# A change to a kernel

A Trainium2 kernel in raw Bass. Each change is traced through the code before it is run; then its result is given, and at the end why.

## The inputs

From the reference program:

~~~python
D_MODEL = 1024
BATCH = 1
SEQ = 2048
DEPTH = 1
CTX_LEN = 256
GRID_W = 64
D_MIX = D_MODEL
D_MLSTM = D_MIX // 2
D_HYENA = D_MIX - D_MLSTM
MLSTM_HEADS = 4
MLSTM_HEAD_DIM = D_MLSTM // MLSTM_HEADS
MLSTM_CHUNK = 64
N_GATES = 4 * MLSTM_HEADS
SHORT_CONV = 3
HYENA_ORDER = 2
FILTER_BANDS = 8
FILTER_EMB = 1 + 2 * FILTER_BANDS
FILTER_HIDDEN = 64
DECAY_TARGET = 1e-2
FAST_DECAY_PCT = 0.3
SLOW_DECAY_PCT = 1.5
MIN_DECAY = math.log(DECAY_TARGET) / SLOW_DECAY_PCT
MAX_DECAY = math.log(DECAY_TARGET) / FAST_DECAY_PCT
RMS_EPS = 1e-6
SPLIT_SIZES = [2 * D_MLSTM, D_MLSTM, D_MLSTM, D_MLSTM, N_GATES, (HYENA_ORDER + 1) * D_HYENA, D_HYENA]
D_IN = sum(SPLIT_SIZES)
kernel_name = "hybrid_mlstm_hyena_prefix_dit"
~~~

The reference program's inputs, by name, type and shape:

~~~text
x: float32 [1, 2048, 1024]
c: float32 [1, 1024]
ctx: float32 [1, 256, 1024]
c_ctx: float32 [1024]
w_mod: float32 [1, 1024, 3072]
b_mod: float32 [1, 3072]
pre_gain: float32 [1, 1024]
post_gain: float32 [1, 1024]
w_in: float32 [1, 1024, 4624]
b_gates: float32 [1, 16]
conv_qk_w: float32 [1, 3, 1024]
conv_qk_b: float32 [1, 1024]
mh_gain: float32 [1, 512]
hy_conv_w: float32 [1, 3, 1536]
hy_conv_b: float32 [1, 1536]
filt_w1: float32 [1, 17, 64]
filt_b1: float32 [1, 64]
filt_freq: float32 [1, 2, 64]
filt_w2: float32 [1, 64, 64]
filt_b2: float32 [1, 64]
filt_w3: float32 [1, 64, 1024]
filt_bias: float32 [1, 2, 512]
w_out: float32 [1, 1024, 1024]
~~~

## The kernel

This version passes the check below. Parts that the changes do not touch are left out, as marked.

~~~python
from collections import namedtuple
from contextlib import ExitStack
import math
import numpy as np
import concourse.bass as bass
from concourse import mybir
from concourse.alu_op_type import AluOpType as ALU
ACT = mybir.ActivationFunctionType
AX = mybir.AxisListType
F32 = mybir.dt.float32
F32R = mybir.dt.float32r
P = 128
D = 1024
KD = D // P
T_LAT, T_CTX = 2048, 256
T_ALL = T_CTX + T_LAT
NT_CTX, NT_LAT = T_CTX // P, T_LAT // P
NT = NT_CTX + NT_LAT
# ... lines 19 to 21 left out
CH = 512
EPS = 1e-6
SLOT = 256
N_SLOTS = 18
TILE = 512
HID = 64
HALF_T = T_LAT // 2
MAGIC = 12582912.0
TWO_PI_A = 6.28125
# ... lines 31 to 40 stand in the diff
    sb = lambda name, shape, dt=F32: ctx.enter_context(nc.sbuf_tensor(name, shape, dt))
    ps = lambda name, shape, dt=F32: ctx.enter_context(nc.psum_tensor(name, shape, dt))
    return sb, ps
def spread(src):
    return src.partition_broadcast(P)
def wait_count(engine, sem, g, per, const):
    if not isinstance(g, int):
        engine.wait_ge(sem, g * per + const)
    elif per * g + const > 0:
        engine.wait_ge(sem, per * g + const)
# ... lines 51 to 53 left out
EDGE = 2
# ... lines 55 to 57 left out
K_TILES, V_TILES, B_TILES, A_TILES = 20, NT + EDGE, 16, NT_LAT + EDGE
# ... lines 59 to 77 left out
class Opening:
    def __init__(self, nc, ctx, base):
        sem = sem_maker(nc, ctx)
        at = lambda name, shape, offset, dt=F32: nc.alloc_sbuf_tensor_at(name, shape, dt, offset=base + offset)
# ... lines 82 to 87 left out
        self.xin = at("xin", [P, T_LAT], X_AT)
        self.group_in = sem("group_in")
        self.bias_in = sem("bias_in_h")
        self.x_in = sem("x_in")
# ... lines 92 to 100 left out
    def load_x(self, sp, s, block_row):
        sp.dma_start(self.xin[:, :], s["hy"][block_row]).then_inc(self.x_in, 16)
def project(nc, d, s, svec, ident, hidden, opening):
    with ExitStack() as ctx:
        sb, ps = mem_makers(nc, ctx)
        sem = sem_maker(nc, ctx)
        stage = sb("stage", [P, 3, KD, SLOT])
        w_hi = sb("w_hi", [P, 2, KD, SLOT], F32R)
        w_lo = sb("w_lo", [P, 2, KD, SLOT], F32R)
        with nc.sbuf_tensor("mods", [P, N_MOD - 3, KD, SLOT], F32) as mods:
# ... lines 111 to 132 left out
        whole = work[:, 0:2 * TILE]
# ... lines 134 to 151 left out
        rows = [work[:, 0:D], work[:, D:2 * D]] + \
            [stage[:, 2, :, :].rearrange("p k n -> p (k n)")[:, i * D:(i + 1) * D] for i in range(2)]
        bank = [ps(f"bank{i}", [P, TILE]) for i in range(8)]
# ... lines 155 to 179 left out
        bank_free = sem("bank_free")
# ... lines 181 to 215 left out
        def _(sp):
            def load_x(j):
                src = d["ctx"][j * P:(j + 1) * P, :] if j < NT_CTX else d["x"][(j - NT_CTX) * P:(j - NT_CTX + 1) * P, :]
                sp.dma_start(rows[row_of(j)], src).then_inc(x_loaded[row_of(j)], 16)
# ... lines 220 to 229 left out
            for par in range(2):
                sp.wait_ge(mod_used, par + 1)
                sp.dma_start(stage[:, par, :, :], d["w_in"][par]).then_inc(w_loaded[par], 16)
# ... lines 233 to 238 left out
            def load_after(item, par):
                sp.wait_ge(w_hi_ready, item + 1)
                sp.wait_ge(w_lo_ready, item + 1)
                sp.dma_start(stage[:, par, :, :], d["w_in"][item + 1]).then_inc(w_loaded[par], 16)
            sp.wait_ge(w_hi_ready, 1)
            sp.wait_ge(w_lo_ready, 1)
            sp.dma_start(stage[:, 0, :, 0:P], d["w_gate"]).then_inc(w_loaded[0], 16)
# ... lines 246 to 254 left out
            def load_gate(c):
                if c:
                    sp.wait_ge(gate_step, KD * c)
                else:
                    sp.wait_ge(xt_ready, NT)
                sp.dma_start(stage_g, d["w_mod"][N_MOD + c]).then_inc(gate_in, 16)
            def row_transfers(n):
# ... lines 262 to 297 left out
                if n == ROWS_OUT:
                    sp.wait_ge(dve_row, 13)
                    sp.wait_ge(act_row, 6)
                    for dr in range(2):
                        sp.dma_start(s["rows"][dr], mrow[:, dr, :]).then_inc(rows_out, 16)
# ... lines 303 to 358 left out
            for m in range(B_TILES):
# ... lines 360 to 366 left out
                if m == 8:
                    for slot in range(4):
                        sp.wait_ge(stored[slot], 16 * len(range(slot, O0, 4)))
                    sp.wait_ge(tile_ready, Z0 + B_TILES // 2)
# ... lines 371 to 376 left out
        def _(pe):
            def turn(j):
# ... lines 379 to 465 left out
            with pe.Fori(0, 4) as g:
                for half in range(2):
                    weights(2 * g + (5 + half))
                    for m in range(8):
                        b, j = divmod(m, 4)
                        m += 8 * half
                        pe.wait_ge(bank_free, B_TILES * g + (Q0 + m - 3))
                        channels_tile((Q0 + m) % 4, (5 + half) % 2, b * P, *LAT_T[j])
            def hidden_sums(layer):
                for j in range(2):
                    cut = slice(j * TILE, (j + 1) * TILE)
                    w, src = (fw2[:, :], hidden[:, cut]) if layer else (fw1[:, :], feats[:, cut])
                    pe.matmul(bank[4 + j][:, :], w, src, start=True, stop=True).then_inc(hid_sum, 1)
# ... lines 479 to 500 left out
        def _(act):
# ... lines 502 to 518 left out
            def high(j):
                act.wait_ge(ht_act, j + 1)
                act.wait_ge(ht_dve, j + 1)
                act.copy(h_hi[:, :, bass.ts(j, P)], ht[j % 2]).then_inc(hi_ready, 1)
            def split(item, par, loads, done_tiles, width=SLOT):
# ... lines 524 to 526 left out
                act.copy(w_hi[:, par, :, 0:width], stage[:, par, :, 0:width]).then_inc(w_hi_ready, 1)
            def begin(n, slot, turn):
                act.wait_ge(tile_ready, n + 1)
                if not (isinstance(turn, int) and turn == 0):
                    act.wait_ge(stored[slot], 16 * turn)
# ... lines 532 to 535 left out
            def conv_begin(n, slot, turn, c, r, width, blk):
# ... lines 537 to 539 left out
                act.copy(raw[r][:, 0:width], bank[slot][:, 0:width]).then_inc(raw_ready, 1)
# ... lines 541 to 550 left out
            def take_mod(row):
# ... lines 552 to 554 left out
                act.copy(modrow[row % 2], bank[row][0:2, :]).then_inc(mod_rows, 1)
# ... lines 556 to 610 left out
            for i, (t, c0, width) in enumerate(pair_steps(NT)):
# ... lines 612 to 618 left out
                if n == TAKE_COLS:
                    act.wait_ge(rows_turned, 1)
                    act.wait_ge(gate_sum, 4)
                    act.copy(cols, bank[5][:, 0:6 * HC]).then_inc(cols_ready, 1)
# ... lines 623 to 651 left out
            for m in range(B_TILES):
# ... lines 653 to 656 left out
                if m == 9:
                    act.wait_ge(hid_ready, 4)
                    act.wait_ge(w_lo_ready, 19)
                    for e in range(2):
                        high = slice(e * HALF_P, (e + 1) * HALF_P)
                        act.copy(opening.layer[high, e, :], hidden[high, :]).then_inc(opening.layer_hi, 1)
                    act.wait_ge(opening.group_in, 32)
                    act.copy(opening.w3_hi[:, :], opening.w3[:, :]).then_inc(opening.w3_high, 1)
        @block.gpsimd
        def _(pool):
# ... lines 667 to 692 left out
        def _(dve):
# ... lines 694 to 755 left out
            for n in range(K_TILES + 1):
# ... lines 757 to 760 left out
                if n:
                    m, _, width = k_tile(n - 1)
# ... lines 763 to 895 left out
class Early:
    def __init__(self, nc, ctx, base):
        sem = sem_maker(nc, ctx)
        at = lambda name, shape, offset: nc.alloc_sbuf_tensor_at(name, shape, F32, offset=base + offset)
# ... lines 900 to 926 left out
        for half in range(2):
# ... lines 928 to 934 left out
def mixer(nc, d, s, out, ident, early):
    with ExitStack() as ctx:
        sb, ps = mem_makers(nc, ctx)
# ... lines 938 to 960 left out
        late = nc.alloc_sbuf_tensor_at("late", [P, 6 * D], F32, offset=early.raw_offset)
# ... lines 962 to 999 left out
        x_in = [sem(f"xo_in{i}") for i in range(2)]
# ... lines 1001 to 1045 left out
        def _(sp):
# ... lines 1047 to 1080 left out
            def load_x(n):
                b = n % 2
                if n < 2:
                    sp.wait_ge(wo_low_m, HEADS)
                sp.dma_start(x[:, b], d["x"][bass.ts(lat(n), P), :]).then_inc(x_in[b], 16)
# ... lines 1086 to 1089 left out
            for c in range(SLOTS, NT):
                load_kv(c)
                if c == 5:
                    sp.wait_ge(early.y_out, 16 * GROUPS)
# ... lines 1094 to 1119 left out
        def _(pool):
# ... lines 1121 to 1140 left out
            def scale_q(n, dr):
# ... lines 1142 to 1145 left out
                pool.tensor_tensor(w, w, qT[:, kv_slot(n)], ALU.mult).then_inc(q_scaled, 1)
            def gates(n):
# ... lines 1148 to 1150 left out
                pool.tensor_tensor(og[:, b], h, og[:, b], ALU.mult).then_inc(gated, 1)
                pool.wait_ge(gated, n + 1)
                pool.tensor_tensor(zg[:, b], og[:, b], zg[:, b], ALU.mult).then_inc(zz_ready, 1)
# ... lines 1154 to 1195 left out
        def _(pe):
# ... lines 1197 to 1298 left out
        def _(act):
# ... lines 1300 to 1308 left out
            def take_backward(c):
                slot = {0: NT_LAT - 1, 1: NT_LAT}.get(c, c - 3)
                act.wait_ge(ub_ready, backward_done(c))
                act.copy(CB[:, slot].rearrange("p (a b) v -> p a b v", a=2), psN[:, 1]).then_inc(ub_taken, 1)
# ... lines 1313 to 1315 left out
            def high_wo(k):
                act.wait_ge(early.wo_in, 48)
                if k < HEADS:
                    if k == 0:
                        act.wait_ge(early.y_out, 16 * GROUPS)
# ... lines 1321 to 1323 left out
                else:
                    act.copy(w_hi[:, k, :], raw[:, k, :]).then_inc(wo_high, 1)
# ... lines 1326 to 1360 left out
            def high_hyena(n):
# ... lines 1362 to 1364 left out
                act.copy(y_hi[:, HEADS:KD, :], yh[:, n % 2]).then_inc(yh_hi, 1)
            def high_mlstm(n):
# ... lines 1367 to 1369 left out
                act.copy(y_hi[:, 0:HEADS, :], psY[:, :, :]).then_inc(ym_hi, 1)
# ... lines 1371 to 1404 left out
        def _(dve):
# ... lines 1406 to 1427 left out
            def low_wo(k):
                dve.wait_ge(wo_high, k + 1)
                dve.scalar_tensor_tensor(w_lo[:, k, :], raw[:, k, :], gains[:, k:k + 1],
                                         w_hi[:, k, :].bitcast(F32), ALU.mult, ALU.subtract).then_inc(wo_low_m, 1)
# ... lines 1432 to 1451 left out
            def heads_out(n):
# ... lines 1453 to 1460 left out
                dve.scalar_tensor_tensor(dn, size, -1.0, floor, ALU.mult, ALU.max).then_inc(den_step, 1)
# ... lines 1462 to 1466 left out
                dve.tensor_tensor(h.rearrange("p (a b) v -> p a b v", a=2), psN[:, 0, :, :, 0:DH],
                                  dn[:, 0].unsqueeze(3).to_broadcast([P, 2, 2, DH]), ALU.mult).then_inc(h_step, 1)
# ... lines 1469 to 1499 left out
            def gate_out(n):
# ... lines 1501 to 1505 left out
                for c in range(2):
                    cut = slice(c * TILE, (c + 1) * TILE)
                    dve.wait_ge(squared, 2 * n + c + 1)
                    dve.tensor_tensor(z[:, b, cut], acc[:, c, :], gate[:, cut], ALU.mult).then_inc(z_ready, 1)
            def residual(n):
# ... lines 1511 to 1513 left out
                dve.wait_ge(x_in[b], 16 * (n // 2) + 16)
# ... lines 1515 to 1532 left out
                    gate_out(n - 2)
                if n >= 2:
                    residual(n - 2)
GROUPS = CH // P
# ... lines 1537 to 1542 stand in the diff
BANKS = 8
def inner_pairs(u, norm):
    tiles = []
    for t in range(Q_TILES):
        tiles += [(u, "inverse", t)] if u != "P" else []
        tiles += [(u, "f_inner", t)]
        tiles += [(u, "norm", norm)] if norm is not None and t == NORM_AFTER else []
# ... lines 1550 to 1560 stand in the diff
def filter_rows_tiles(u):
# ... lines 1562 to 1569 stand in the diff
        tiles += inner_and_outer(o) + filter_rows_tiles(o)
        tiles += in_time_tiles(o) if ahead and o == 0 else []
        tiles += inner_pairs(o, 0 if ahead else None)
# ... lines 1573 to 1588 stand in the diff
    if stage in ("in_time", "x_inner", "back"):
        return "dve"
    if stage in ("x_outer", "turn", "x_rows", "f_inner") and t % 2:
        return "dve"
    return "act"
Place = namedtuple("Place", "nth bank taken_by count before")
OPENING = opening_tiles()
GROUP = unit_tiles(0, True) + unit_tiles(1, True)
TAIL = unit_tiles(0, False) + unit_tiles(1, False)
# ... lines 1598 to 1600 left out
def placed(tiles, start, earlier):
    places, free, counts = {}, dict(earlier), {"act": 0, "dve": 0}
    for i, tile in enumerate(tiles):
        e, bank = taker(tile), (start + i) % BANKS
# ... lines 1605 to 1608 left out
IN_OPENING, LEFT = placed(OPENING, -FILLED_FIRST, {})
IN_GROUP, LEFT_BY_GROUP = placed(GROUP, 0, LEFT)
IN_TAIL, _ = placed(TAIL, 0, LEFT)
assert LEFT == LEFT_BY_GROUP
def hyena(nc, d, s, ident, hidden, opening, early):
    with ExitStack() as ctx:
        sb, ps = mem_makers(nc, ctx)
        sem = sem_maker(nc, ctx)
        layer, w3, w3_hi, w3_lo = opening.layer, opening.w3, opening.w3_hi, opening.w3_lo
        fb, window, xin = opening.fb, opening.window, opening.xin
        sb("layer_h", [P, LAYER_BYTES // 4])
        ones = sb("ones_h", [P, P])
# ... lines 1621 to 1630 stand in the diff
        Bf = sb("Bf", [P, NQ, 8, N2])
        A2f = sb("A2f", [P, NQ, P])
        assert nc.sbuf_base == early.raw_offset + HANDED_BYTES - X_AT
        x2 = sb("x2", [P, T_LAT])
        tables = sb("tables", [P, 2, NQ, P])
        H = sb("H", [P, 2, NQ, P])
        spectrum = sb("spectrum", [P, NQ, P])
        zh = sb("zh", [P, T_LAT])
        nat = sb("nat", [P, N2, P])
# ... lines 1640 to 1653 stand in the diff
        const_in = sem("const_in_h")
        const_set = sem("const_set_h")
        group_in, x_in = opening.group_in, opening.x_in
        gates_in = sem("gates_in")
        spread_in = [sem(f"spread_in{t}") for t in range(Q_TILES)]
        layer_lo, w3_high, w3_low = opening.layer_lo, opening.w3_high, opening.w3_low
        square_part = sem("square_part")
        summed = sem("tile_summed")
        taken = {"act": sem("taken_act"), "dve": sem("taken_dve")}
# ... lines 1663 to 1667 left out
        f_ready = sem("f_ready")
# ... lines 1669 to 1672 left out
            return tile[0] == "P" or isinstance(g, int) and g == 0
# ... lines 1674 to 1677 left out
        def wait_filled(engine, g, tile):
            if in_opening(g, tile):
                engine.wait_ge(summed, IN_OPENING[tile].nth)
            else:
                wait_count(engine, summed, g, len(GROUP), FILLED_FIRST + place(g, tile).nth)
            return place(g, tile).bank
        def wait_taken(engine, g, tile, groups_ago=0):
            at = IN_GROUP[tile] if groups_ago else place(g, tile)
            e = at.taken_by
            if in_opening(g, tile):
                engine.wait_ge(taken[e], at.count)
            else:
                wait_count(engine, taken[e], g, TAKEN[e], FIRST[e] + at.count - groups_ago * TAKEN[e])
        def wait_all_taken(engine, g, u, stage, tiles):
            for t in (tiles - 2, tiles - 1):
                wait_taken(engine, g, (u, stage, t))
        def wait_bank(g, tile):
            at = place(g, tile)
            if at.before:
                e, n = at.before
                if in_opening(g, tile):
                    nc.tensor.wait_ge(taken[e], n)
                else:
                    wait_count(nc.tensor, taken[e], g, TAKEN[e], FIRST[e] + n)
            return at.bank
        @block.sync
        def _(sp):
# ... lines 1705 to 1711 stand in the diff
            sp.wait_ge(w3_low, 1)
# ... lines 1713 to 1720 stand in the diff
                    for part in range(2):
                        src = spectrum[part * HALF_P:(part + 1) * HALF_P, 4 * t:4 * t + 4, :]
# ... lines 1723 to 1733 stand in the diff
                        opening.load_third(sp, d, g + 1)
# ... lines 1735 to 1742 stand in the diff
                wait_taken(sp, g, (1, "back", F_TILES - 1))
                sp.dma_start(s["y"][:, :, g, :].rearrange("c p t -> p c t"),
                             x2[:, :].rearrange("p (c t) -> p c t", t=P)).then_inc(y_out, 16)
                if ahead:
# ... lines 1747 to 1749 left out
            with sp.Fori(1, GROUPS - 1) as g:
# ... lines 1751 to 1753 left out
        def _(pool):
# ... lines 1755 to 1761 left out
            def body(g):
                add_crossed(g, 0)
                wait_count(pool, gates_in, g, 32, 32)
                pool.tensor_tensor(x2[:, :], x2[:, :], zh[:, :], ALU.mult).then_inc(gated, 1)
# ... lines 1766 to 1769 left out
            body(GROUPS - 1)
        @block.tensor
        def _(pe):
            def outer_tile(g, tile, src, t):
                dst = by_k1[wait_bank(g, tile)]
                for i in range(2):
# ... lines 1776 to 1787 stand in the diff
                    mm = pe.transpose(dst[:, i, :], src[:, 4 * t + i, :, :].rearrange("p a n -> p (a n)"), ident[:, :])
                mm.then_inc(summed, 1)
            def in_time(g, u):
                for t in range(W_TILES):
                    dst = bank[wait_bank(g, (u, "in_time", t))]
# ... lines 1793 to 1797 left out
                    mm.then_inc(summed, 1)
            def norm(g, u, order, unit):
                wait_count(pe, n2_summed, g, 2, unit)
                pe.matmul(bank[wait_bank(g, (u, "norm", order))][:, 0:P], ones[:, :], sums[:, :],
                          start=True, stop=True).then_inc(summed, 1)
            def filter_rows(g, u):
                wait_all_taken(pe, g, u, "f_outer", S_TILES)
                for t in range(Q_TILES):
                    to_rows(g, (u, "f_rows", t), Bf, t)
            def inner_tile(g, u, stage, rows, src, t):
                wait_taken(pe, g, (u, rows, t))
                dst = by_four[wait_bank(g, (u, stage, t))]
                for i in range(4):
                    mm = pe.matmul(dst[:, i, :], tables[:, 0, 4 * t + i, :], src[:, 4 * t + i, :], start=True, stop=True)
                mm.then_inc(summed, 1)
            def inverse(g, o, t):
                wait_count(pe, added, g, 2 * Q_TILES, o * Q_TILES + t + 1)
                dst = by_four[wait_bank(g, (o, "inverse", t))]
                for i in range(4):
# ... lines 1817 to 1835 stand in the diff
                    to_rows(g, (o, "x_rows", t), B, t)
            pe.wait_ge(layer_lo, 2)
# ... lines 1838 to 1844 stand in the diff
                if n % 4 == 0:
                    pe.wait_ge(square_part, n // 4 + 1)
# ... lines 1847 to 1853 stand in the diff
            norm(0, "P", 1, 1)
            filter_rows(0, "P")
            pe.wait_ge(filter_in, 16)
# ... lines 1857 to 1879 stand in the diff
                        in_time(g, o)
                    for t in range(Q_TILES):
                        inverse(g, o, t)
                        inner_tile(g, o, "f_inner", "f_rows", A2f, t)
                        if ahead and t == NORM_AFTER:
                            norm(g, o, 0, o + 2)
                else:
                    for t in range(Q_TILES):
                        inner_tile(g, o, "x_inner", "x_rows", A2, t)
# ... lines 1889 to 1917 stand in the diff
            body(0, True)
            with pe.Fori(1, GROUPS - 1) as g:
                body(g, True)
            body(GROUPS - 1, False)
        def outer_view(dst, t):
# ... lines 1923 to 1933 stand in the diff
                wait_count(act, group_in, g, 32, 32 * loads)
                act.copy(w3_hi[:, :], w3[:, :]).then_inc(w3_high, 1)
            def square(g, u, order, buffer):
                wait_taken(act, g, ("P" if u == "P" else 0, "in_time", W_TILES - 1))
                act.activation(buffer, f[:, order], ACT.Square).then_inc(squared, 1)
            def root(g, u, order):
                src = bank[wait_filled(act, g, (u, "norm", order))]
                act.activation(total[:, :], src[:, 0:P], ACT.Sqrt, bias=guard[:, 0:1]).then_inc(taken["act"], 1)
            def take_turned(g, u, dst):
                for t in range(0, F_TILES, 2):
                    take(g, (u, "turn", t), dst[:, 4 * t:4 * t + 4])
            def take_signal_rows(g, o):
                for t in range(0, Q_TILES, 2):
                    take(g, (o, "x_rows", t), A2[:, 4 * t:4 * t + 4])
# ... lines 1948 to 1956 left out
                for t in (2 * i, 2 * i + 1):
                    wait_taken(act, 0, ("P", "in_time", t))
                cut = slice(4 * i, 4 * i + 4)
                act.activation(in_Bf[:, cut], f[:, 0, cut], ACT.Square).then_inc(square_part, 1)
# ... lines 1961 to 1988 stand in the diff
                if ahead:
                    square(g, o, o, in_Bf)
                for t in range(Q_TILES):
                    take_inverse(g, o, t)
                    if more:
# ... lines 1994 to 2002 stand in the diff
            body(0, True)
            with act.Fori(1, GROUPS - 1) as g:
                body(g, True)
            body(GROUPS - 1, False)
        @block.vector
        def _(dve):
            def take(g, tile, dst):
                src = by_four[wait_filled(dve, g, tile)]
                dve.tensor_copy(dst, src).then_inc(taken["dve"], 1)
            def take_outer(g, u, stage, dst, tiles=range(1, S_TILES, 2)):
                for t in tiles:
                    src = by_k1[wait_filled(dve, g, (u, stage, t))]
                    dve.tensor_copy(outer_view(dst, t), src).then_inc(taken["dve"], 1)
            def take_turned(g, u, dst):
                for t in range(1, F_TILES, 2):
                    take(g, (u, "turn", t), dst[:, 4 * t:4 * t + 4])
            def take_signal_rows(g, o):
                for t in range(1, Q_TILES, 2):
                    take(g, (o, "x_rows", t), A2[:, 4 * t:4 * t + 4])
# ... lines 2022 to 2024 left out
            def weigh(g, u, loads):
                wait_count(dve, group_in, g, 32, 32 * loads)
                for t in range(W_TILES):
                    src = by_order[wait_filled(dve, g, (u, "in_time", t))]
                    at = slice(2 * t, 2 * t + 2)
                    dve.tensor_tensor(f[:, :, at, :].rearrange("p o n c -> p n o c"), src,
                                      window[:, at, :].unsqueeze(2).to_broadcast([P, 2, 2, P]),
                                      ALU.mult).then_inc(taken["dve"], 1)
# ... lines 2033 to 2039 left out
            def scale(g, order, unit):
# ... lines 2041 to 2047 left out
                wait_count(dve, opening.bias_in, g, 16, 16 if unit < 2 else 32)
                row = f[P // 2:P // 2 + 1, order, 0, :]
                dve.tensor_tensor(row, row, fb[P // 2:P // 2 + 1, order, :], ALU.add).then_inc(f_ready, 1)
# ... lines 2051 to 2055 left out
            take_outer(0, 0, "x_outer", B, (1,))
            scale(0, 0, 0)
            take_outer(0, 0, "x_outer", B, (3, 5, 7))
            sum_squares(0, 1, in_A2f)
            invert(0, "P", 1)
            scale(0, 1, 1)
# ... lines 2062 to 2068 stand in the diff
                if t >= 2:
                    wait_count(dve, added, g, 2 * Q_TILES, o * Q_TILES + t - 1)
                src, at = by_four[wait_filled(dve, g, (o, "x_inner", t))], slice(4 * t, 4 * t + 4)
                re, im = slice(0, HALF_P), slice(HALF_P, P)
                dve.tensor_tensor(prod[:, at, :], src, H[:, 0, at, :], ALU.mult)
                dve.tensor_tensor(crossed[im, t % 2], src[re], H[re, 1, at, :], ALU.mult)
                dve.scalar_tensor_tensor(crossed[re, t % 2], src[im], -1.0, H[im, 1, at, :], ALU.mult, ALU.mult)\
# ... lines 2076 to 2086 stand in the diff
                    if o == 0:
                        if not (isinstance(g, int) and g == 0):
                            low_w3(g, 2)
                        weigh(g, 0, 2)
                    sum_squares(g, o + 2, in_Bf)
                if more:
                    take_spectrum(g, o, 1)
                    take_spectrum(g, o, 3)
                if ahead:
                    invert(g, o, 0)
                if more:
                    take_spectrum(g, o, 5)
                if ahead:
                    scale(g, o, o + 2)
# ... lines 2101 to 2116 stand in the diff
            body(0, True)
            with dve.Fori(1, GROUPS - 1) as g:
                body(g, True)
            body(GROUPS - 1, False)
def build(nc, d, out, stages=("project", "hyena", "output")):
# ... lines 2122 to 2129 left out
    with ExitStack() as ctx:
        svec = ctx.enter_context(nc.sbuf_tensor("svec", [P, KD, 2], F32))
        ident = ctx.enter_context(nc.sbuf_tensor("ident", [P, P], F32))
        with nc.sbuf_tensor("hidden", [P, HALF_T], F32) as hidden:
            handed = nc.sbuf_base
            opening, early = Opening(nc, ctx, handed), Early(nc, ctx, handed)
            project(nc, d, s, svec, ident, hidden, opening)
            if "hyena" in stages:
                hyena(nc, d, s, ident, hidden, opening, early)
        if "output" in stages:
            mixer(nc, d, s, out, ident, early)
# ... lines 2141 to 2167 stand in the diff
    f = np.float32
    pos = np.arange(T_LAT, dtype=f)
    bands = np.arange(1, 9, dtype=f)
    ang = f(2.0 * math.pi / T_LAT) * pos[:, None] * bands[None, :]
    feats = np.concatenate([(pos / f(T_LAT))[:, None], np.sin(ang), np.cos(ang)], -1).astype(f)
# ... lines 2173 to 2184 left out
def lay_out(a):
# ... lines 2186 to 2188 left out
    qk, v, o, zm, g, hy, zh = np.split(w, cuts[:-1], axis=1)
# ... lines 2190 to 2194 left out
    for kind in range(4):
        at = slice(32 * kind, 32 * kind + HEADS)
# ... lines 2197 to 2204 left out
    outer, tables, back = dft_tables()
    feats, window = filter_tables()
    row = np.arange(P)
    before = row[:, None] <= row[None, :]
# ... lines 2209 to 2238 left out
~~~

## The check

Each version is built for the chip and then run in the instruction-level simulator with its race detector on. The run must end, and the outputs must be finite and agree with the reference within bounds. A version can fail by a data race, a semaphore race, a deadlock, NaN or inf, wrong values, a read of memory that it has not written, or a refusal by the build. The simulator fills memory that was never written with NaN and refuses most reads of bytes that still belong to an earlier tile.

## Change 1, to the kernel above

~~~diff
--- before.py
+++ after.py
@@ -31,10 +31,11 @@
 TWO_PI_B = 2 * math.pi - TWO_PI_A
 PI_DOWN = 3.1415925
 N2 = 16
-N1 = 192
-N = N1 * N2
-K1 = N1 // 2
-NQ = K1 // 4
+FOLD = 4
+LONG = N2 * FOLD
+N1 = 48
+N = N1 * LONG
+NQ = N1 // 2
 def sem_maker(nc, ctx):
     return lambda name: ctx.enter_context(nc.semaphore(name))
 def mem_makers(nc, ctx):
@@ -1537,6 +1538,7 @@
 S_TILES = N2 // 2
 Q_TILES = NQ // 4
 F_TILES = N2 // 4
+ROW_TILES = NQ // 4
 W_TILES = N2 // 2
 HALF_P = P // 2
 NORM_AFTER = 4
@@ -1550,11 +1552,14 @@
     return tiles
 def filter_outer_tiles(u):
     return [(u, "f_outer", t) for t in range(S_TILES)]
+def early_outer(o):
+    return range(0, 0 if o else 3)
 def inner_and_outer(o):
-    tiles = []
+    tiles, late = [], range(len(early_outer(o)), S_TILES)
+    slots = Q_TILES - 1
     for t in range(Q_TILES):
         tiles += [(o, "x_inner", t)]
-        tiles += filter_outer_tiles(o)[S_TILES * t // (Q_TILES - 1):S_TILES * (t + 1) // (Q_TILES - 1)]
+        tiles += [(o, "f_outer", late[k]) for k in range(len(late) * t // slots, min(len(late) * (t + 1) // slots, len(late)))]
     return tiles
 def in_time_tiles(u):
     return [(u, "in_time", t) for t in range(W_TILES)]
@@ -1562,8 +1567,18 @@
     return [(u, "f_rows", t) for t in range(Q_TILES)]
 def signal_tiles(o, stage):
     return [(o, stage, t) for t in range({"x_outer": S_TILES, "turn": F_TILES, "x_rows": Q_TILES}[stage])]
+def back_tiles(o):
+    rows, back = [(o, "back_rows", t) for t in range(ROW_TILES)], [(o, "back", t) for t in range(F_TILES)]
+    return rows[0:3] + back[0:1] + rows[3:4] + back[1:2] + rows[4:6] + back[2:4]
+def back_turn_outer():
+    tiles = back_tiles(0)
+    turn, outer = signal_tiles(0, "turn"), signal_tiles(1, "x_outer")
+    return (tiles[:-1] + turn[0:1] + tiles[-1:] + turn[1:2] + outer[0:2] + turn[2:3] + outer[2:4] + turn[3:4]
+            + outer[4:8])
 def unit_head(o, more):
-    return signal_tiles(o, "x_outer") + (signal_tiles(o, "turn") if more else []) + signal_tiles(o, "x_rows")
+    if o == 0:
+        return signal_tiles(0, "x_outer") + [(0, "f_outer", t) for t in early_outer(0)] + signal_tiles(0, "x_rows")
+    return (signal_tiles(1, "turn") if more else []) + signal_tiles(1, "x_rows")
 def unit_body(o, ahead):
     more, tiles = ahead or o == 0, []
     if more:
@@ -1573,16 +1588,13 @@
     else:
         tiles += [(o, "x_inner", t) for t in range(Q_TILES)]
         tiles += [(o, "inverse", t) for t in range(Q_TILES)]
-    for t in range(F_TILES + 1):
-        tiles += [(o, "back_rows", 2 * t + r) for r in range(2)] if t < F_TILES else []
-        tiles += [(o, "back", t - 1)] if t else []
-    return tiles
+    return tiles + (back_tiles(1) if o else back_turn_outer())
 def unit_tiles(o, ahead):
     return unit_head(o, ahead or o == 0) + unit_body(o, ahead)
 def opening_tiles():
     tiles = in_time_tiles("P") + signal_tiles("P", "turn") + [("P", "norm", 0)] + signal_tiles(0, "x_outer")
     tiles += filter_outer_tiles("P") + [("P", "norm", 1)] + filter_rows_tiles("P") + inner_pairs("P", None)
-    tiles += signal_tiles(0, "x_rows") + signal_tiles(0, "turn")
+    tiles += signal_tiles(0, "x_rows") + [(0, "f_outer", t) for t in early_outer(0)]
     return tiles + unit_body(0, True) + unit_tiles(1, True)
 def taker(tile):
     _, stage, t = tile
@@ -1621,10 +1633,10 @@
         guard = sb("guard_h", [P, 1])
         sums = sb("sums", [P, P])
         total = sb("total", [P, P])
-        outer = sb("outer", [P, 2 * K1])
-        back = sb("back", [K1, 2, P])
-        sb("rest_h", [P, 184])
-        x1 = sb("x1", [P, N2, P])
+        outer = sb("outer", [P, 2 * FOLD * NQ])
+        back = sb("back", [P, 3, P])
+        sb("rest_h", [P, 56])
+        x1 = sb("x1", [P, T_LAT])
         assert nc.sbuf_base == early.raw_offset
         sb("x_h", [P, T_LAT])
         f = sb("f", [P, 2, N2, P])
@@ -1640,14 +1652,15 @@
         B = sb("B", [P, NQ, 8, N2])
         Bi = B[:, :, :, :].rearrange("p q a n -> p (q a n)").rearrange("p (m q j) -> p m q j", q=NQ, j=4)
         A2 = sb("A2", [P, NQ, P])
-        Ai = sb("Ai", [K1, 2, N2, P])
+        Bi_rows = B[:, :, :, :].rearrange("p q a n -> p (q a n)").rearrange("p (b k) -> p b k", k=P)
+        Ai = sb("Ai", [P, NQ, P])
         prod = sb("prod", [P, NQ, P])
         crossed = hidden[:, :].rearrange("p (b q c) -> p b q c", b=2, q=4)
         in_Bf = Bf[:, :, :, :].rearrange("p q a n -> p (q a n)")[:, 0:N2 * P].rearrange("p (n c) -> p n c", n=N2)
         in_A2f = A2f[:, 0:N2, :]
         bank = [ps(f"bank_h{i}", [P, TILE]) for i in range(BANKS)]
         by_four = [b[:, :].rearrange("p (b n) -> p b n", b=4) for b in bank]
-        by_k1 = [b[:, 0:4 * K1].rearrange("p (b a q) -> p b a q", b=2, a=8) for b in bank]
+        by_k1 = [b[:, 0:2 * 8 * NQ].rearrange("p (b a q) -> p b a q", b=2, a=8) for b in bank]
         by_order = [b[:, :].rearrange("p (n o c) -> p n o c", n=2, o=2) for b in bank]
         start_in = sem("start_in")
         filter_in = sem("filter_in")
@@ -1705,7 +1718,7 @@
             def load_gates(g):
                 sp.dma_start(x2[:, :], s["hy"][g + 2 * GROUPS]).then_inc(gates_in, 16)
                 sp.dma_start(zh[:, :], s["zh"][g]).then_inc(gates_in, 16)
-            sp.dma_start(outer[:, :], d["outer"].rearrange("p a k -> p (a k)")).then_inc(start_in, 16)
+            sp.dma_start(outer[:, :], d["outer"]).then_inc(start_in, 16)
             sp.dma_start(tables[:, 0, :, :], d["tables"][:, 0]).then_inc(filter_in, 16)
             for dst, src in ((tables[:, 1, :, :], d["tables"][:, 1]), (back[:, :, :], d["back"])):
                 sp.dma_start(dst, src).then_inc(const_in, 16)
@@ -1713,8 +1726,8 @@
             for t in (W_TILES - 2, W_TILES - 1):
                 wait_taken(sp, 0, ("P", "in_time", t))
             opening.load_third(sp, d, 1)
-            wait_filled(sp, 0, ("P", "turn", F_TILES - 1))
-            opening.load_x(sp, s, GROUPS)
+            def load_gate(g):
+                sp.dma_start(x1[:, :], s["hy"][g + GROUPS]).then_inc(x_in, 16)
             def spread_spectrum(g, u):
                 for t in range(Q_TILES):
                     wait_taken(sp, g, (u, "f_inner", t))
@@ -1723,11 +1736,12 @@
                         for half in range(2):
                             sp.dma_start(H[half * HALF_P:(half + 1) * HALF_P, part, 4 * t:4 * t + 4, :], src)\
                               .then_inc(spread_in[t], 16)
+            load_gate(0)
             spread_spectrum(0, "P")
             load_gates(0)
             def body(g, ahead):
                 if ahead:
-                    wait_filled(sp, g, (0, "turn", F_TILES - 1))
+                    wait_filled(sp, g, (0, "x_rows", 0))
                     opening.load_x(sp, s, g + 1)
                     wait_count(sp, f_ready, g, 2, 2)
                     if not (isinstance(g, int) and g == 0):
@@ -1735,8 +1749,8 @@
                     opening.load_bias(sp, d, g + 1)
                 spread_spectrum(g, 0)
                 if ahead:
-                    wait_filled(sp, g, (1, "turn", F_TILES - 1))
-                    opening.load_x(sp, s, g + (GROUPS + 1))
+                    wait_filled(sp, g, (0, "turn", F_TILES - 1))
+                    load_gate(g + 1)
                     spread_spectrum(g, 1)
                 else:
                     early.load(sp, d, s)
@@ -1776,12 +1790,11 @@
                     mm = pe.matmul(dst[:, i, :, :].rearrange("p a q -> p (a q)"), src[:, 2 * t + i, :], outer[:, :],
                                    start=True, stop=True)
                 mm.then_inc(summed, 1)
-            def turn_x(g, u):
-                for t in range(F_TILES):
-                    dst = by_four[wait_bank(g, (u, "turn", t))]
-                    for i in range(4):
-                        mm = pe.transpose(dst[:, i, :], xin[:, 4 * t + i:T_LAT:N2], ident[:, :])
-                    mm.then_inc(summed, 1)
+            def turn_tile(g, u, src, t):
+                dst = by_four[wait_bank(g, (u, "turn", t))]
+                for i in range(4):
+                    mm = pe.transpose(dst[:, i, :], src[:, 4 * t + i:T_LAT:N2], ident[:, :])
+                mm.then_inc(summed, 1)
             def to_rows(g, tile, src, t):
                 dst = by_four[wait_bank(g, tile)]
                 for i in range(4):
@@ -1817,19 +1830,33 @@
                     q = 4 * t + i
                     mm = pe.matmul(dst[:, i, :], prod[:, q, :], tables[:, 1, q, :], start=True, stop=True)
                 mm.then_inc(summed, 1)
-            def outer_signal(g, o):
-                for t in range(S_TILES):
-                    if t % 2 == 0:
-                        if o:
-                            wait_taken(pe, g, (0, "back", t // 2))
-                        elif isinstance(g, int) and g == 0:
-                            wait_taken(pe, g, ("P", "turn", t // 2))
-                        else:
-                            wait_taken(pe, g, (1, "turn", t // 2), 1)
-                    outer_tile(g, (o, "x_outer", t), nat, t)
-            def turn_next(g, o):
-                wait_count(pe, x_in, g, 32, 32 + 16 * o)
-                turn_x(g, o)
+            def outer_signal(g, o, t):
+                if t % 2 == 0:
+                    if o:
+                        wait_taken(pe, g, (0, "turn", t // 2))
+                    elif isinstance(g, int) and g == 0:
+                        wait_taken(pe, g, ("P", "turn", t // 2))
+                    else:
+                        wait_taken(pe, g, (1, "turn", t // 2), 1)
+                outer_tile(g, (o, "x_outer", t), nat, t)
+            def outer_filter(g, o, t):
+                if t == 0:
+                    wait_count(pe, f_ready, g, 2, o + 2)
+                outer_tile(g, (o, "f_outer", t), f[:, 1 - o], t)
+            def back_rows(g, o, t):
+                dst = by_four[wait_bank(g, (o, "back_rows", t))]
+                for i in range(4):
+                    mm = pe.transpose(dst[:, i, :], Bi_rows[:, 4 * t + i, :], ident[:, :])
+                mm.then_inc(summed, 1)
+            def back_tile(g, o, t):
+                wait_taken(pe, g, (o, "back_rows", (6 * t + 5) // 4))
+                dst = bank[wait_bank(g, (o, "back", t))]
+                for half in range(2):
+                    for b in (0, 2, 1):
+                        at = 2 * P * half + HALF_P * b
+                        mm = pe.matmul(dst[:, at:at + P], Ai[:, 6 * t + 3 * half + b, :], back[:, b, :],
+                                       start=(b == 0), stop=(b == 1))
+                mm.then_inc(summed, 1)
             def signal_rows(g, o):
                 wait_all_taken(pe, g, o, "x_outer", S_TILES)
                 for t in range(Q_TILES):
@@ -1838,7 +1865,8 @@
             pe.wait_ge(w3_low, 1)
             in_time(0, "P")
             pe.wait_ge(x_in, 16)
-            turn_x(0, "P")
+            for t in range(F_TILES):
+                turn_tile(0, "P", xin, t)
             pe.wait_ge(const_set, 2)
             dst = bank[wait_bank(0, ("P", "norm", 0))][:, 0:P]
             for n in range(N2):
@@ -1847,7 +1875,8 @@
                 mm = pe.matmul(dst, ones[:, :], in_Bf[:, n, :], start=(n == 0), stop=(n == N2 - 1))
             mm.then_inc(summed, 1)
             pe.wait_ge(start_in, 16)
-            outer_signal(0, 0)
+            for t in range(S_TILES):
+                outer_signal(0, 0, t)
             pe.wait_ge(f_ready, 1)
             for t in range(S_TILES):
                 outer_tile(0, ("P", "f_outer", t), f[:, 0], t)
@@ -1857,23 +1886,29 @@
             for t in range(Q_TILES):
                 inner_tile(0, "P", "f_inner", "f_rows", A2f, t)
             signal_rows(0, 0)
-            turn_next(0, 0)
+            for t in early_outer(0):
+                outer_filter(0, 0, t)
             pe.wait_ge(const_in, 32)
             def unit(g, o, ahead):
                 more = ahead or o == 0
-                if not (isinstance(g, int) and g == 0 and o == 0):
-                    outer_signal(g, o)
+                if o:
                     if more:
-                        turn_next(g, o)
-                    signal_rows(g, o)
+                        wait_count(pe, x_in, g, 32, 48)
+                        for t in range(F_TILES):
+                            turn_tile(g, 1, xin, t)
+                    signal_rows(g, 1)
+                elif not (isinstance(g, int) and g == 0):
+                    for t in range(S_TILES):
+                        outer_signal(g, 0, t)
+                    for t in early_outer(0):
+                        outer_filter(g, 0, t)
+                    signal_rows(g, 0)
                 if more:
                     for _, stage, t in inner_and_outer(o):
                         if stage == "x_inner":
                             inner_tile(g, o, "x_inner", "x_rows", A2, t)
                         else:
-                            if t == 0:
-                                wait_count(pe, f_ready, g, 2, o + 2)
-                            outer_tile(g, (o, "f_outer", t), f[:, 1 - o], t)
+                            outer_filter(g, o, t)
                     filter_rows(g, o)
                     if ahead and o == 0:
                         wait_count(pe, w3_low, g, 1, 2)
@@ -1889,29 +1924,16 @@
                     for t in range(Q_TILES):
                         inverse(g, o, t)
                 wait_taken(pe, g, (o, "inverse", Q_TILES - 1))
-                for t in range(F_TILES + 1):
-                    if t < F_TILES:
-                        for r in range(2):
-                            dst = by_four[wait_bank(g, (o, "back_rows", 2 * t + r))]
-                            for i in range(4):
-                                mm = pe.transpose(dst[0:K1, i, :], Bi[:, N2 * r + 4 * t + i, :, :].rearrange("c q j -> c (q j)"),
-                                                  ident[:, :])
-                            mm.then_inc(summed, 1)
-                    if t:
-                        n2 = 4 * (t - 1)
-                        wait_taken(pe, g, (o, "back_rows", 2 * t - 1))
-                        dst = by_four[wait_bank(g, (o, "back", t - 1))]
-                        if o == 0:
-                            for r in range(2):
-                                mm = pe.matmul(dst[:, :, :], back[:, r, :],
-                                               Ai[:, r, n2:n2 + 4, :].rearrange("k n c -> k (n c)"),
-                                               start=(r == 0), stop=(r == 1))
-                        else:
-                            for i in range(4):
-                                for r in range(2):
-                                    mm = pe.matmul(dst[:, i, :], Ai[:, r, n2 + i, :], back[:, r, :],
-                                                   start=(r == 0), stop=(r == 1))
-                        mm.then_inc(summed, 1)
+                for u, stage, t in back_tiles(1) if o else back_turn_outer():
+                    if stage == "back_rows":
+                        back_rows(g, o, t)
+                    elif stage == "back":
+                        back_tile(g, o, t)
+                    elif stage == "turn":
+                        wait_taken(pe, g, (0, "back", t))
+                        turn_tile(g, 0, x1, t)
+                    else:
+                        outer_signal(g, 1, t)
             def body(g, ahead):
                 unit(g, 0, ahead)
                 unit(g, 1, ahead)
@@ -1923,11 +1945,11 @@
             return dst[:, :, :, 2 * t:2 * t + 2].rearrange("p q a n -> p n a q")
         @block.scalar
         def _(act):
-            def take(g, tile, dst, rows=P):
+            def take(g, tile, dst):
                 src = by_four[wait_filled(act, g, tile)]
-                act.copy(dst, src[0:rows]).then_inc(taken["act"], 1)
-            def take_outer(g, u, stage, dst, step):
-                for t in range(0, S_TILES, step):
+                act.copy(dst, src).then_inc(taken["act"], 1)
+            def take_outer(g, u, stage, dst, tiles):
+                for t in tiles:
                     src = by_k1[wait_filled(act, g, (u, stage, t))]
                     act.copy(outer_view(dst, t), src).then_inc(taken["act"], 1)
             def high_w3(g, loads):
@@ -1961,28 +1983,31 @@
             take_turned(0, "P", nat)
             root(0, "P", 0)
             square(0, "P", 1, in_A2f)
-            take_outer(0, 0, "x_outer", B, 2)
-            take_outer(0, "P", "f_outer", Bf, 1)
+            take_outer(0, 0, "x_outer", B, range(0, S_TILES, 2))
+            take_outer(0, "P", "f_outer", Bf, range(S_TILES))
             root(0, "P", 1)
             take_filter_rows(0, "P")
             for t in range(Q_TILES):
                 take_spectrum(0, "P", t)
             take_signal_rows(0, 0)
+            take_outer(0, 0, "f_outer", Bf, early_outer(0))
             high_w3(0, 2)
-            take_turned(0, 0, x1)
             def take_inverse(g, o, t):
                 src = by_four[wait_filled(act, g, (o, "inverse", t))]
                 act.copy(Bi[:, :, 4 * t:4 * t + 4, :],
                          src.rearrange("p q (m j) -> p m q j", j=4)).then_inc(taken["act"], 1)
             def unit(g, o, ahead):
                 more = ahead or o == 0
-                if not (isinstance(g, int) and g == 0 and o == 0):
-                    take_outer(g, o, "x_outer", B, 2)
+                if o:
                     if more:
-                        take_turned(g, o, nat if o else x1)
-                    take_signal_rows(g, o)
+                        take_turned(g, 1, nat)
+                    take_signal_rows(g, 1)
+                elif not (isinstance(g, int) and g == 0):
+                    take_outer(g, 0, "x_outer", B, range(0, S_TILES, 2))
+                    take_outer(g, 0, "f_outer", Bf, early_outer(0))
+                    take_signal_rows(g, 0)
                 if more:
-                    take_outer(g, o, "f_outer", Bf, 1)
+                    take_outer(g, o, "f_outer", Bf, range(len(early_outer(o)), S_TILES))
                     if ahead and o == 0 and not (isinstance(g, int) and g == 0):
                         high_w3(g, 2)
                     take_filter_rows(g, o)
@@ -1994,9 +2019,16 @@
                         take_spectrum(g, o, t)
                     if ahead and t == NORM_AFTER:
                         root(g, o, 0)
-                for t in range(F_TILES):
-                    for r in range(2):
-                        take(g, (o, "back_rows", 2 * t + r), Ai[:, r, 4 * t:4 * t + 4, :], K1)
+                for tile in back_tiles(1) if o else back_turn_outer():
+                    _, stage, t = tile
+                    if taker(tile) != "act":
+                        continue
+                    if stage == "back_rows":
+                        take(g, tile, Ai[:, 4 * t:4 * t + 4, :])
+                    elif stage == "turn":
+                        take(g, tile, nat[:, 4 * t:4 * t + 4])
+                    else:
+                        take_outer(g, 1, "x_outer", B, (t,))
             def body(g, ahead):
                 unit(g, 0, ahead)
                 unit(g, 1, ahead)
@@ -2062,7 +2094,6 @@
             for t in range(1, Q_TILES, 2):
                 take_spectrum(0, "P", t)
             take_signal_rows(0, 0)
-            take_turned(0, 0, x1)
             low_w3(0, 2)
             def products(g, o, t):
                 wait_count(dve, spread_in[t], g, 2 * 64, 64 * (o + 1))
@@ -2076,11 +2107,13 @@
                    .then_inc(taken["dve"], 1)
             def unit(g, o, ahead):
                 more = ahead or o == 0
-                if not (isinstance(g, int) and g == 0 and o == 0):
-                    take_outer(g, o, "x_outer", B)
+                if o:
                     if more:
-                        take_turned(g, o, nat if o else x1)
-                    take_signal_rows(g, o)
+                        take_turned(g, 1, nat)
+                    take_signal_rows(g, 1)
+                elif not (isinstance(g, int) and g == 0):
+                    take_outer(g, 0, "x_outer", B)
+                    take_signal_rows(g, 0)
                 for t in range(Q_TILES):
                     products(g, o, t)
                 if ahead:
@@ -2101,16 +2134,19 @@
                 if o:
                     wait_count(dve, gated, g, 1, 1)
                 else:
-                    for t in (F_TILES - 2, F_TILES - 1):
-                        wait_taken(dve, g, (0, "turn", t))
-                for t in range(F_TILES):
-                    tile = by_four[wait_filled(dve, g, (o, "back", t))]
-                    if o:
-                        y = x2[:, :].rearrange("p (t n) -> p n t", n=N2)[:, 4 * t:4 * t + 4, :]
-                        ins = dve.tensor_tensor(y, tile, y, ALU.mult)
+                    wait_count(dve, x_in, g, 32, 48 if ahead else 32)
+                for tile in back_tiles(1) if o else back_turn_outer():
+                    _, stage, t = tile
+                    if taker(tile) != "dve":
+                        continue
+                    if stage == "back":
+                        src = bank[wait_filled(dve, g, tile)][:, :].rearrange("p (n b m) -> p m b n", n=4, b=FOLD)
+                        y = (x2 if o else x1)[:, :].rearrange("p (m b n) -> p m b n", b=FOLD, n=N2)[:, :, :, 4 * t:4 * t + 4]
+                        dve.tensor_tensor(y, src, y, ALU.mult).then_inc(taken["dve"], 1)
+                    elif stage == "turn":
+                        take(g, tile, nat[:, 4 * t:4 * t + 4])
                     else:
-                        ins = dve.tensor_tensor(nat[:, 4 * t:4 * t + 4, :], tile, x1[:, 4 * t:4 * t + 4, :], ALU.mult)
-                    ins.then_inc(taken["dve"], 1)
+                        take_outer(g, 1, "x_outer", B, (t,))
             def body(g, ahead):
                 unit(g, 0, ahead)
                 unit(g, 1, ahead)
@@ -2141,27 +2177,33 @@
 def columns(v):
     return np.ascontiguousarray(v.reshape(-1, P).T)
 def dft_tables():
-    n1, k1 = np.arange(P), np.arange(K1)
-    n2, k2 = np.arange(N2), np.arange(N2)
+    n1, k1 = np.arange(P // FOLD), np.arange(NQ)
+    n2, k2 = np.arange(LONG), np.arange(LONG)
     ang = -2 * np.pi * np.outer(n1, k1 + 0.5) / N1
-    outer = np.stack([np.cos(ang), np.sin(ang)], 1)
-    fwd = np.zeros((NQ, 4, 2, N2, 4, 2, N2))
-    inv = np.zeros((NQ, 4, 2, N2, 4, 2, N2))
+    outer = np.zeros((P // FOLD, FOLD, 2, FOLD, NQ))
+    for b in range(FOLD):
+        outer[:, b, 0, b], outer[:, b, 1, b] = np.cos(ang), np.sin(ang)
+    outer = outer.reshape(P, 2 * FOLD * NQ)
+    fwd = np.zeros((NQ, 2, LONG, 2, LONG))
+    inv = np.zeros((NQ, 2, LONG, 2, LONG))
     for q in range(NQ):
-        for j in range(4):
-            a = -2 * np.pi * (n2[:, None] * (NQ * j + q + 0.5) / N + n2[:, None] * k2 / N2)
-            c, z = np.cos(a), np.sin(a)
-            fwd[q, j, 0, :, j, 0, :], fwd[q, j, 1, :, j, 0, :] = c, -z
-            fwd[q, j, 0, :, j, 1, :], fwd[q, j, 1, :, j, 1, :] = z, c
-            c, z = c.T, -z.T
-            inv[q, j, 0, :, j, 0, :], inv[q, j, 1, :, j, 0, :] = c, -z
-            inv[q, j, 0, :, j, 1, :], inv[q, j, 1, :, j, 1, :] = z, c
-    fwd = fwd.transpose(0, 2, 1, 3, 5, 4, 6).reshape(NQ, P, P)
-    inv = inv.transpose(0, 2, 1, 3, 5, 6, 4).reshape(NQ, P, P)
+        a = -2 * np.pi * (n2[:, None] * (q + 0.5) / N + n2[:, None] * k2 / LONG)
+        c, z = np.cos(a), np.sin(a)
+        fwd[q, 0, :, 0, :], fwd[q, 1, :, 0, :] = c, -z
+        fwd[q, 0, :, 1, :], fwd[q, 1, :, 1, :] = z, c
+        c, z = c.T, -z.T
+        inv[q, 0, :, 0, :], inv[q, 1, :, 0, :] = c, -z
+        inv[q, 0, :, 1, :], inv[q, 1, :, 1, :] = z, c
+    fwd = fwd.reshape(NQ, P, P)
+    inv = inv.reshape(NQ, P, 2, FOLD, N2).transpose(0, 1, 4, 3, 2).reshape(NQ, P, P)
+    tables = np.stack([fwd, inv], 0).transpose(2, 0, 1, 3)
     ang = 2 * np.pi * np.outer(k1 + 0.5, n1 + N1 // 3) / N1
-    back = np.stack([np.cos(ang), -np.sin(ang)], 1) * (2.0 / N)
-    back = back.reshape(4, NQ, 2, P).transpose(1, 0, 2, 3).reshape(K1, 2, P)
-    tables = np.stack([fwd, inv], 0).transpose(2, 0, 1, 3)
+    whole = np.zeros((4, NQ, 2, 2, 4, 2, P // FOLD))
+    for pair in range(4):
+        for i in range(2):
+            whole[pair, :, i, 0, pair, i], whole[pair, :, i, 1, pair, i] = np.cos(ang), -np.sin(ang)
+    whole = whole.reshape(3, P, 2 * P) * (2.0 / N)
+    back = np.stack([whole[b, :, HALF_P * b:HALF_P * b + P] for b in range(3)], 1)
     f = lambda a: np.ascontiguousarray(a.astype(np.float32))
     return f(outer), f(tables), f(back)
 def filter_tables():
~~~

### Trace

1. The hunks in order.
- Constants: `N1` 192 to 48, `LONG` 64, `NQ` 24, `N` 3072. `ROW_TILES` is new (6).
- Tile lists: `early_outer`, `inner_and_outer`, `back_tiles`, `back_turn_outer`, `unit_head`, `unit_body`, `opening_tiles`. These set banks and counts of `summed` and `taken`.
- SBUF: `outer`, `back`, `rest_h`, `x1`, `Bi_rows`, `Ai`; PSUM view: `by_k1`.
- SP: flat `outer` load; the wait on `("P", "turn", 3)` with its `load_x` removed; `load_gate` added (DMA into `x1`, on `x_in`); new triggers for `load_x` and `load_gate`.
- PE: `turn_tile`, `outer_signal`, `outer_filter`, `back_rows`, `back_tile`, new unit order.
- ACT: `take` loses `rows`, `take_outer` gets a tile list, new drain order.
- DVE: opening `take_turned` removed, `x_in` wait added, new back/turn/x_outer drains.
- Host: new `dft_tables`.

2. Sizes. `NQ` was 192/2/4 = 24 and is 48/2 = 24. `outer` holds 192 floats before and after. `back` grows 256 to 384 and `rest_h` shrinks 184 to 56, so both sums are 440 and the base assertion at `early.raw_offset` holds. `x1` stays 2048 floats. `Ai` falls from 4096 to 3072. `Bi_rows` is 3072/128 = 24 rows. `by_k1` takes 2*8*24 = 384 columns of 512, as before.

3. Is the forward transform consistent? Time is 64*n1 + 16*b + n, so partition time//16 is 4*n1 + b, the row order of `outer[P // FOLD, FOLD, ...]`. Its columns are (part, b, q), which `outer_view` places in `B[q, a, n]`, giving row part*64 + 16*b + n. That is the (part, LONG) order of `fwd`. Frequency q + 0.5 + 48*k2 covers half the spectrum and 2/N restores the rest. Consistent.

4. Inverse. The table columns are n*8 + 2*b + part. `take_inverse` splits them as m = 2n + b//2 and j = 2*(b%2) + part. Four m values of 96 elements fill 384 = three rows of `Bi_rows`. Block 0 touches pairs 0,1 (columns 0 to 127), block 1 pairs 1,2 (64 to 191), block 2 pairs 2,3 (128 to 255). This is `HALF_P * b`. The largest `Ai` index is 18+3+2 = 23. The output columns (n, b, m) match DVE's view. Values agree.

5. Does the partial overlap in one bank accumulate properly? The order is b = 0, 2, 1. For half 0, b=0 starts at 0..127 and clears the bank's bits. b=2 without start finds clear bits at 128..255 and overwrites. b=1 adds at 64..191, all set. Half 1 starts at 256, clearing bits again after half 0 is complete, and repeats at 384 and 320. By the PSUM page of the Trainium skill a start clears bits and not data, so half 0 survives. This closes.

6. Back ordering. `(6 * t + 5) // 4` gives rows 1, 2, 4, 5 for t = 0..3. `back_tiles` has rows 0-2 before back 0, row 3 before back 1, and rows 4-5 before backs 2 and 3. All `back_rows` go to ACT, so one count covers earlier ones.

7. Buffers under the new interleave. Turn t waits `(0, "back", t)` and reads `x1` indices 4t+i mod 16, exactly what that back tile writes. `x_outer` 1,t waits turn t//2 before reading `nat`. Writing `B` from `x_outer` 1 needs its tile filled, which PE issues after every `back_rows`. MATMULs complete in program order, so this closes. Early `f_outer` in group g waits `f_ready` 2g+2; for g=1 that is 4, the last scale of group 0, after `sum_squares` has released `in_Bf`. Also closed.

8. Tile order. Late filter tiles for o=0 are 3..7, one each in t = 0..4 and none at t=5. GROUP has 77 + 53 = 130 tiles; the old had 71 + 63 = 134. Neither is a multiple of 8, but banks restart per group and `before` comes from `LEFT`; opening and group have the same ending. Engine drain orders in the opening (x_rows, then three f_outer) and in the group (x_outer, f_outer, x_rows) match PE's.

9. Steady state of `x_in`. Initial `xin` makes 16, `load_gate(0)` 32, `load_x(1)` 48, `load_gate(1)` 64. DVE in group g, o=0 waits 48+32g, the full sum of the loads that may be in flight, so no part count can fool it. `load_gate(g+1)` is behind `(0, "turn", 3)` filled, which needs back 3 taken, after that DVE wait. PE waits 48+32g in unit 1 while `load_gate(g+1)` may post, but the value was already known through DVE. Last group: 32 + 96 = 128 equals eight loads of 16.

10. Opening of `x_in`. PE does `in_time(0, "P")`, then `pe.wait_ge(x_in, 16)`, then reads `xin`. Previously SP held the next `x_in` DMA behind `wait_filled(sp, 0, ("P", "turn", F_TILES - 1))`, which follows that PE wait. The diff removes the line. What now precedes `load_gate(0)`? SP waits `w3_low` 1 and `("P", "in_time", 6)` and `7` taken. PE fills both before reaching `wait_ge(x_in, 16)`. `load_third` and two function definitions follow, then `load_gate(0)` is issued. Nothing orders its 16 increments after PE's wait.

11. Can the increments stand in for each other? The DMA page of the Trainium skill says that two DMAs in flight sharing one semaphore can meet a threshold early, since each engine posts its own +1; on HWDGE, issue order does not order completion. PE's 16 can be a mix of `xin` and `x1` completions unless the first load was waited on, or otherwise proved complete, before `load_gate(0)` is issued. The place where the project block issues that load, and any wait on it, is left out; the printed lines show only PE's wait. A premature pass would let the transposes read an incomplete `xin`, but the unordered increment comes first.

12. Forecast. Layout, PSUM accumulation, bank placement and tail loads close. The remaining fault is `load_gate(0)` incrementing `x_in` unordered with `pe.wait_ge(x_in, 16)`, met near the start of the hyena block. An unseen completion wait in the project block could make it harmless, so some chance of a pass stays. The expected first failure is a semaphore race.

Verdict before the run: it fails with a semaphore race (chance of passing: 37 in 100).

### Result

The version passed the check.

## Why change 1 passed

A near version failed with a data race:

~~~text
PsumBankConflict: PSUM bank conflict (core 0): PE WRITE(bank1) and the earlier Activation READ(bank1) both use PSUM bank 1, partitions 0-31, and nothing orders them: the earlier instruction is Activation instruction #253 and engine PE is only synchronized with Activation instructions through #250.
Prior Instruction I-4363 : ACT Activation out=[dt.float32@work_set+1536:[[3072, 128], [1, 512]]] in=[dt.float32@bank1_set:[[512, 128], [1, 512]], dt.float32@coef_set+31:[[80, 128], [1, 1]], dt.float32@coef_set+29:[[80, 128], [1, 1]], 0] func=ActivationFunctionType.Identity  update:S[bank_free]++1
[cut]
~~~

From that version to this one:

~~~diff
--- before.py
+++ after.py
@@ -1539,5 +1539,5 @@
 Q_TILES = NQ // 4
 F_TILES = N2 // 4
-B_TILES = NQ // 4
+ROW_TILES = NQ // 4
 W_TILES = N2 // 2
 HALF_P = P // 2
@@ -1569,5 +1569,5 @@
     return [(o, stage, t) for t in range({"x_outer": S_TILES, "turn": F_TILES, "x_rows": Q_TILES}[stage])]
 def back_tiles(o):
-    rows, back = [(o, "back_rows", t) for t in range(B_TILES)], [(o, "back", t) for t in range(F_TILES)]
+    rows, back = [(o, "back_rows", t) for t in range(ROW_TILES)], [(o, "back", t) for t in range(F_TILES)]
     return rows[0:3] + back[0:1] + rows[3:4] + back[1:2] + rows[4:6] + back[2:4]
 def back_turn_outer():
@@ -1853,8 +1853,8 @@
                 dst = bank[wait_bank(g, (o, "back", t))]
                 for half in range(2):
-                    for b in range(3):
+                    for b in (0, 2, 1):
                         at = 2 * P * half + HALF_P * b
                         mm = pe.matmul(dst[:, at:at + P], Ai[:, 6 * t + 3 * half + b, :], back[:, b, :],
-                                       start=(half == 0 and b == 0), stop=(half == 1 and b == 2))
+                                       start=(b == 0), stop=(b == 1))
                 mm.then_inc(summed, 1)
             def signal_rows(g, o):
~~~

The rule comes from Python and the printed code: module globals are looked up when the functions run. `B_TILES` is already 16 in `K_TILES, V_TILES, B_TILES, A_TILES = 20, NT + EDGE, 16, NT_LAT + EDGE`, and the project block uses it. The new count of six row tiles could most easily have taken that name. `ROW_TILES = NQ // 4` keeps 16 intact.

The near version rebound `B_TILES` to 24 // 4 = 6 before `build` ran. PE still emits 2 * 8 = 16 tiles per trip, yet `pe.wait_ge(bank_free, B_TILES * g + (Q0 + m - 3))` advances by 6 instead of 16, so at g = 1 it asks for 10 too few. The ACT and SP loops over `range(B_TILES)` also shrink, and `m == 8` and `m == 9` are never reached. The message fits: PE writes bank 1 while an ACT read that updates `bank_free` is not covered; ACT is known through #250, the read is #253. The PE line is likely this wait's tile or a neighbour, since the message does not name it.

The matmul reorder does not explain that message. By the PSUM page's bit rules both orders give the right sums; the old order was not run in isolation.

On a chip. No chip run of this version is shown, and a pass in the simulator leaves that open.

The trace in hindsight. Step 12 and the last clause of step 11 went wrong. Step 10's "Nothing orders its 16 increments after PE's wait" is true of the printed lines, but it covers the second load only. The race also needs those increments to be unordered after the increments of the first `xin` load, and step 11 admits that this was not established, yet step 12 made it the forecast. The passing run reported no semaphore race there. The printed lines do not show what closes it, so they supported a doubt and no verdict.

No step visited the new module name. Step 1 lists "`ROW_TILES` is new (6)" and never searches the file for other tile counts. The line with `B_TILES` = 16 and the `bank_free` wait would have shown that a distinct name mattered, and that this one is distinct.

The recounts hold: 77 + 53 = 130 tiles against 71 + 63 = 134, 440 floats for `back` and `rest_h`, 128 on `x_in` in the last group. Step 5's PSUM reasoning is right.

To carry over. When a change adds a module-level constant to a file whose kernel stages share globals, search for every other binding and use of that name, semaphore thresholds included. A second load on a semaphore races with a wait for the first only if its increments are ordered neither after that wait nor after the first load's increments.
